# A change to a kernel

A Trainium2 kernel in raw Bass. Each change is traced through the code before it is run; then its result is given, and at the end why.

## The inputs

From the reference program:

~~~python
D_MODEL = 1024
BATCH = 1
SEQ = 1024
DEPTH = 1
HEAD_DIM = 64
RET_HEADS = 8
NSA_Q_HEADS = 8
NSA_KV_HEADS = 2
NSA_GROUP = NSA_Q_HEADS // NSA_KV_HEADS
RET_WIDTH = RET_HEADS * HEAD_DIM
NSA_WIDTH = NSA_Q_HEADS * HEAD_DIM
MIX_WIDTH = RET_WIDTH + NSA_WIDTH
KV_WIDTH = NSA_KV_HEADS * HEAD_DIM
RET_CHUNK = 128
RET_THETA = 10000.0
ROPE_THETA = 500000.0
ROPE_DIM = HEAD_DIM // 4
CMP_BLOCK = 32
CMP_STRIDE = 16
CMP_HIDDEN = 256
SEL_BLOCK = 64
SEL_TOPK = 16
WINDOW = 512
NSA_QBLOCK = 64
N_BRANCH = 3
D_FF = 2816
CONV_WIDTH = 3
PLE_DIM = 256
EPS = 1e-6
IN_SIZES = [RET_WIDTH, RET_WIDTH, RET_WIDTH, RET_WIDTH,
            NSA_WIDTH,
            KV_WIDTH, KV_WIDTH, KV_WIDTH, KV_WIDTH, KV_WIDTH, KV_WIDTH,
            NSA_Q_HEADS * N_BRANCH]
IN_WIDTH = int(sum(IN_SIZES))
IN_SPLITS = [int(v) for v in np.cumsum(IN_SIZES)[:-1]]
kernel_name = 'hymba_retnet_nsa_convffn_ple'
_drawn_inputs = setup_inputs
def setup_inputs(seed: int = 0) -> dict:
    key = jax.random.key(seed)
    ks = jax.random.split(key, 24)
    nrm = lambda k, shape, s: jax.random.normal(k, shape, jnp.float32) * s
    L = DEPTH
    inp = {}
    inp['x'] = nrm(ks[0], (BATCH, SEQ, D_MODEL), 1.0)
    inp['p'] = nrm(ks[1], (DEPTH, BATCH, SEQ, PLE_DIM), 1.0)
    offset = jax.random.randint(ks[2], (BATCH, 1), 0, 4096, dtype=jnp.int32)
    inp['positions'] = offset + jnp.arange(SEQ, dtype=jnp.int32)[None, :]
    inp['norm_mix_w'] = 1.0 + nrm(ks[3], (L, D_MODEL), 0.02)
    inp['w_in'] = nrm(ks[4], (L, D_MODEL, IN_WIDTH), D_MODEL ** -0.5)
    inp['ret_gn_w'] = 1.0 + nrm(ks[5], (L, RET_WIDTH), 0.02)
    inp['cmp_pos'] = nrm(ks[6], (L, CMP_BLOCK, HEAD_DIM), 0.02)
    inp['cmp_k_w1'] = nrm(ks[7], (L, CMP_BLOCK * HEAD_DIM, CMP_HIDDEN), (CMP_BLOCK * HEAD_DIM) ** -0.5)
    inp['cmp_k_w2'] = nrm(ks[8], (L, CMP_HIDDEN, HEAD_DIM), CMP_HIDDEN ** -0.5)
    inp['cmp_v_w1'] = nrm(ks[9], (L, CMP_BLOCK * HEAD_DIM, CMP_HIDDEN), (CMP_BLOCK * HEAD_DIM) ** -0.5)
    inp['cmp_v_w2'] = nrm(ks[10], (L, CMP_HIDDEN, HEAD_DIM), CMP_HIDDEN ** -0.5)
    inp['w_out'] = nrm(ks[11], (L, MIX_WIDTH, D_MODEL), MIX_WIDTH ** -0.5)
    inp['norm_ffn_w'] = 1.0 + nrm(ks[12], (L, D_MODEL), 0.02)
    inp['ffn_w_up'] = nrm(ks[13], (L, D_MODEL, 2 * D_FF), D_MODEL ** -0.5)
    inp['ffn_conv_w'] = nrm(ks[14], (L, CONV_WIDTH, D_FF), CONV_WIDTH ** -0.5)
    inp['ffn_conv_b'] = nrm(ks[15], (L, D_FF), 0.01)
    inp['ffn_w_down'] = nrm(ks[16], (L, D_FF, D_MODEL), D_FF ** -0.5)
    inp['ple_w'] = nrm(ks[17], (L, PLE_DIM, D_MODEL), PLE_DIM ** -0.5)
    inp['ple_gate_w'] = nrm(ks[18], (L, D_MODEL, D_MODEL), D_MODEL ** -0.5)
    inp['final_norm_w'] = 1.0 + nrm(ks[19], (D_MODEL,), 0.02)
    return inp
def setup_inputs(seed=0):
    import zlib
    import numpy as np
    out = dict(_drawn_inputs(seed))
    spreads = {}
    factors = {'norm_mix_w': 3.512,
     'ret_gn_w': 6.956,
     'cmp_pos': 57.99,
     'norm_ffn_w': 11.945,
     'ffn_conv_b': 32.301,
     'final_norm_w': 22.845,
     'p': 8.0,
     'ple_w': 8.0,
     'ple_gate_w': 8.0}
    for name, (base, spread) in spreads.items():
        noise = np.random.default_rng([zlib.crc32(name.encode()), seed]).standard_normal(out[name].shape)
        drawn = base * np.exp(spread * noise) if base else spread * noise
        out[name] = __import__('jax').numpy.asarray(drawn.astype(out[name].dtype))
    for name, factor in factors.items():
        out[name] = (out[name] * factor).astype(out[name].dtype)
    return out
~~~

## The kernel

This version passes the check below. Parts that the changes do not touch are left out, as marked.

~~~python
from contextlib import ExitStack
import numpy as np
import concourse.bass as bass
from concourse import mybir
ALU = mybir.AluOpType
ACT = mybir.ActivationFunctionType
AX_X = mybir.AxisListType.X
F32 = mybir.dt.float32
F32R = mybir.dt.float32r
BF16 = mybir.dt.bfloat16
I32 = mybir.dt.int32
P = 128
S = 1024
D = 1024
NT = S // P
# ... lines 16 to 18 left out
QH = 8
G = 2
RG = QH // G
CMP_BLOCK, CMP_STRIDE, CMP_HID = 32, 16, 256
NCMP = (S - CMP_BLOCK) // CMP_STRIDE + 1
CJ = CMP_BLOCK // 2
WIN_T = 4
# ... lines 26 to 30 left out
SCALE = HD ** -0.5
# ... lines 32 to 40 left out
DBG = {}
C_ID = 0
C_DIAG = C_ID + P
C_FAR = C_DIAG + P
C_CMP = C_FAR + P
C_DT = C_CMP + NT * HD
C_KD = C_DT + RH * P
C_QD = C_KD + RH
# ... lines 49 to 55 stand in the diff
    c[:, C_ID:C_ID + P] = p == f
    c[:, C_DIAG:C_DIAG + P] = np.where(f <= p, 0.0, MASKED)
    c[:, C_FAR:C_FAR + P] = np.where(f > p, 0.0, MASKED)
    n = np.arange(NCMP)[None, None, :]
    t = np.arange(NT)[None, :, None] * P + np.arange(P)[:, None, None]
    cm = np.zeros((P, NT, HD))
    cm[:, :, :NCMP] = np.where(n * CMP_STRIDE + CMP_BLOCK - 1 <= t, 0.0, MASKED)
    c[:, C_CMP:C_CMP + NT * HD] = cm.reshape(P, -1)
    log_g = np.log1p(-np.exp2(-5.0 - np.arange(RH)))
    for h in range(RH):
        c[:, C_DT + h * P:C_DT + (h + 1) * P] = np.where(f >= p, np.exp(np.maximum(f - p, 0) * log_g[h]), 0.0)
        c[:, C_KD + h] = np.exp((P - 1.0 - np.arange(P)) * log_g[h])
        c[:, C_QD + h] = np.exp((np.arange(P) + 1.0) * log_g[h])
        c[:, C_CD + h] = np.exp(P * log_g[h])
# ... lines 70 to 76 stand in the diff
    for _ in range(3):
        m = 2.0 ** (np.floor(np.log2(rest)) - 7)
        parts.append(float(np.floor(rest / m) * m))
        rest -= parts[-1]
    return parts + [float(np.float32(rest))]
class Region:
    def __init__(self, nc, at):
        self.nc, self.at = nc, at
# ... lines 85 to 89 left out
def build(nc, xt, x, pt, pos, cst_d, wmix_d, wffn_d, gnw, w_in, cpos, ck_w1, ck_w2, cv_w1, cv_w2,
          w_out, w_up, conv_d, w_down, ple_w, ple_gw, fnw, out):
    proj_d = nc.dram_tensor("proj_d", [S, 6 * CH + 2 * P], F32, **DBG).ap()
    reto_d = nc.dram_tensor("reto_d", [S, RH * HD], F32, **DBG).ap()
    ctx = ExitStack()
    with ctx:
        def sem(name):
            return ctx.enter_context(nc.semaphore(name))
# ... lines 98 to 101 left out
        cst = base.put("cst", [P, C_N], F32)
        ident_r = base.put("ident_r", [P, P], F32R)
        ident_b = base.put("ident_b", [P, P], BF16)
        masks_b = base.put("masks_b", [P, 2 * P + NT * HD], BF16)
        wmix = base.put("wmix", [P, NK], F32)
        gates = base.put("gates", [P, NT, QH, 3], F32)
        ident_f = cst[:, C_ID:C_ID + P]
        diag_b, far_b = masks_b[:, 0:P], masks_b[:, P:2 * P]
        cmp_b = masks_b[:, 2 * P:].rearrange("p (t n) -> p t n", t=NT)
        START = base.at
        r1 = Region(nc, START)
        xth = r1.put("xth", [P, NK, S], F32R)
        xtl = r1.put("xtl", [P, NK, S], F32R)
# ... lines 115 to 154 left out
        xraw = r.put("xraw", [P, XR, S], F32)
        xsq = r.put("xsq", [P, 2, S], F32)
        xacc = r.put("xacc", [P, S], F32)
# ... lines 158 to 167 left out
        nsah = a.put("nsah", [P, 4, S], F32R)
        nsal = a.put("nsal", [P, 4, S], F32R)
        reth = a.put("reth", [P, 4, S], F32R)
        retl = a.put("retl", [P, 4, S], F32R)
        OUT_AT = a.at
        aks = a.put("aks", [P, 2, G, S], F32R)
        akx = a.put("akx", [P, 2, G, S], F32R)
        av2 = a.put("av2", [P, 2, NT, G, 2 * HD], F32R)
        cks = a.put("cks", [P, G * NCMP + 2], F32R)
        ckx = a.put("ckx", [P, G * NCMP + 2], F32R)
        cv2 = a.put("cv2", [NCMP, G, 2 * HD], F32R)
        aro = a.put("aro", [P, 2, RH * HD], F32)
        PROB_AT = a.at
        NPR = S + (WIN_T + 1) * P + HD
        prob = a.put("prob", [P, 2, RG, NPR], F32)
# ... lines 183 to 187 left out
        aqr = a.put("aqr", [P, 2, RG * HD], F32)
        aq2 = a.put("aq2", [P, RG, 2, HD], F32R)
        aqt = a.put("aqt", [P, 2, 512], F32R)
        comb = a.put("comb", [P, 2, 2 * P], F32)
        mx = a.put("mx", [P, 4, 2], F32)
        nb = a.put("nb", [P, 4, 2], F32)
        den = a.put("den", [P, 4, 2], F32)
        rd = a.put("rd", [P, 4, 2], F32)
        rd2 = a.put("rd2", [P, 4, 2], F32)
# ... lines 197 to 201 left out
        kspl = b.put("kspl", [P, 2, NT, G, 2, HD], F32R)
        b = Region(nc, START)
        cw1 = b.put("cw1", [P, 2, CJ, CMP_HID], F32)
        cb = b.put("cb", [P, 2, CJ, G * NCMP], F32)
        chidT = b.put("chidT", [P, 2, 2, G * NCMP], F32)
        cw2 = b.put("cw2", [P, 2, 2, HD], F32)
        cposb = b.put("cposb", [P, CJ], F32)
        c2 = b.put("c2", [G * NCMP, 2 * HD], F32R)
# ... lines 210 to 221 left out
        hth = f.put("hth", [P, NK, S], F32R)
        htl = f.put("htl", [P, NK, S], F32R)
# ... lines 224 to 232 left out
        gate = f.put("gate", [P, S + 2], F32)
        act_ = f.put("act_", [P, S], F32)
        ffa = f.put("ffa", [P, S], F32)
        ffh = f.put("ffh", [P, 2, S], F32R)
        ffl = f.put("ffl", [P, 2, S], F32R)
# ... lines 238 to 246 left out
        sig = g.put("sig", [P, 2, CH], F32)
        pmul = g.put("pmul", [P, 2, CH], F32)
        ost = g.put("ost", [P, 2, D], F32)
        fwb = g.put("fwb", [P, D], F32)
        fst = g.put("fst", [P, 3, NT], F32)
        assert g.at >= f.at
        gwraw = g.put("gwraw", [P, RR, 2, CH], F32)
# ... lines 254 to 260 stand in the diff
        wh_done, wl_done, w_used = sem("wh_done"), sem("wl_done"), sem("w_used")
        pj_done, act_ev, dve_rd, dve_st = sem("pj_done"), sem("act_ev"), sem("dve_rd"), sem("dve_st")
        copy_ev = sem("copy_ev")
        store_s = sems("store", NST)
        dve_chain = sem("dve_chain")
        rin_s = sems("rin", 4)
        q2h_done, q2l_done, k2h_done, k2l_done = sem("q2h_done"), sem("q2l_done"), sem("k2h_done"), sem("k2l_done")
# ... lines 268 to 286 left out
        def slice_at(s, k):
            c, t = divmod(s, NT)
# ... lines 289 to 304 left out
        kt_done, cb_done, hid_done, gelu_done = sem("kt_done"), sem("cb_done"), sem("hid_done"), sem("gelu_done")
        ck_done, ckh_done, ckl_done, ckt_done, cks_done, ckx_done = (
            sem("ck_done"), sem("ckh_done"), sem("ckl_done"), sem("ckt_done"), sem("cks_done"), sem("ckx_done"))
        kh_done, kl_done, kk_done, aks_done, akx_done, akx2_done = (
            sem("kh_done"), sem("kl_done"), sem("kk_done"), sem("aks_done"), sem("akx_done"), sem("akx2_done"))
        aqr_in, aro_in = sems("aqr_in", 2), sems("aro_in", 2)
        aqh_done, aql_done = sem("aqh_done"), sem("aql_done")
# ... lines 312 to 317 stand in the diff
        hsq_done, hms_done, hrs_done, hs_done = sem("hsq_done"), sem("hms_done"), sem("hrs_done"), sem("hs_done")
        ht_full, ht_h, ht_l = sem("ht_full"), sem("ht_h"), sem("ht_l")
        wu_in, wd_in, taps_in = sems("wu_in", 2), sem("wd_in"), sems("taps_in", 2)
        wuh_done, wul_done, wdh_done, wdl_done = sem("wuh_done"), sem("wul_done"), sem("wdh_done"), sem("wdl_done")
        up_g, up_v, gate_ev, tap_done, conv_done, silu_done = (
            sem("up_g"), sem("up_v"), sem("gate_ev"), sem("tap_done"), sem("conv_done"), sem("silu_done"))
        ffa_done, ffh_done, ffl_done, dn_done, dn_add = sem("ffa_done"), sem("ffh_done"), sem("ffl_done"), sem("dn_done"), sem("dn_add")
# ... lines 325 to 330 left out
        NV = NT * G
        def key_tiles(v):
            t = v // G
            w0 = max(0, t - WIN_T)
            return ([(0, j, j * P, P) for j in range(t + 1)]
                    + [(1, j, S + (j - w0) * P, P) for j in range(w0, t + 1)]
                    + [(2, 0, S + (WIN_T + 1) * P, NCMP)])
        def plan_attention():
            per = 2 * RG
            slots = [[] for _ in range(per * (NV + 1) + 3)]
            for v in range(NV):
# ... lines 342 to 346 left out
                for j in range(n + 2):
                    if j < n:
                        tail.append(("turn_p", v, j))
# ... lines 350 to 353 left out
                slots[base + per - 1].append(("sum", v))
                slots[base + per].append(("combine", v))
                if v + 1 < NV:
                    slots[per * v].append(("split_q", v + 1))
                    slots[per * v + RG].append(("turn_q", v + 1))
            return slots
        slots = plan_attention()
# ... lines 361 to 367 stand in the diff
            same = [st for st in plan if st[0] == "turn_p" and whole(st) == kind]
            for n, st in enumerate(same):
                place_of[st] = n % ring
                freed_by[st] = outs_of[same[n - ring][1:]] + 1 if n >= ring else 0
        turn_list = sorted(turns_of, key=turns_of.get)
        NTR = 3
        def skip(st):
# ... lines 375 to 396 left out
        def _(sp):
            sp.dma_start(cst[:], cst_d).then_inc(cst_in, 16)
            sp.dma_start(wmix[:], wmix_d).then_inc(cst_in, 16)
            sp.dma_start(posi[:], pos).then_inc(cst_in, 16)
            def load_slice(j):
                if j >= RR:
                    sp.wait_ge(wl_done, j - RR + 1)
                c, k = divmod(j, NK)
# ... lines 405 to 438 left out
            def load_q(v):
                if v >= 2:
                    sp.wait_ge(aql_done, v - 1)
                t, g_ = divmod(v, G)
                at = 4 * CH + g_ * RG * HD
                sp.dma_start(aqr[:, v % 2], proj_d[t * P:(t + 1) * P, at:at + RG * HD]).then_inc(aqr_in[v % 2], 16)
# ... lines 445 to 448 left out
            for v in range(NV):
# ... lines 450 to 452 left out
            sp.wait_ge(qk_done, 2 * RG * NV)
            sp.dma_start(h[:], x.rearrange("(t p) d -> p t d", p=P)).then_inc(h_in, 16)
            sp.wait_ge(pv_done, len(outs_of))
            for j in range(2 * NK):
                if j >= RR:
                    sp.wait_ge(owl_done, j - RR + 1)
                half, k = divmod(j, NK)
# ... lines 460 to 480 left out
            for m in range(2 * NP_ + NK):
# ... lines 482 to 486 left out
                else:
                    half, k = divmod(2 * (m - 2 * NP_), NK)
# ... lines 489 to 497 left out
        def _(pool):
# ... lines 499 to 504 left out
            nc.gpsimd.tensor_tensor(rstd[:], ms[:], cst[:, C_HALF:C_HALF + NT], ALU.pow).then_inc(rstd_done, 1)
            def store(s):
                c, t = divmod(s, NT)
# ... lines 508 to 529 left out
            def ret_norm(r):
                pool.wait_ge(var_done, r + 1)
                nc.gpsimd.tensor_tensor(gst[:, 3], gst[:, 2], cst[:, C_HALF:C_HALF + RH], ALU.pow).then_inc(orstd_done, 1)
            def ret_store(r):
                pool.wait_ge(oout_done, r + 1)
                pool.dma_start(reto_d[r * P:(r + 1) * P, :], oout[:].rearrange("p a d -> p (a d)")).then_inc(reto_s, 16)
            def ret_load_next(r):
                ret_load(r + 1)
            table = {16: [(ret_load_next, ())], 36: [(ret_gate, ())], 43: [(ret_norm, ())], 48: [(ret_store, ())]}
            for s in range(NS + 1):
                for k in range(NK):
                    if k == 0 and s >= 1:
                        store(s - 1)
# ... lines 543 to 548 stand in the diff
                    .then_inc(hrs_done, 1)
            for t in range(NT):
                pool.wait_ge(fms_done, t + 1)
                nc.gpsimd.tensor_tensor(fst[:, 2, t:t + 1], fst[:, 1, t:t + 1], cst[:, C_HALF:C_HALF + 1], ALU.pow) \
                    .then_inc(frs_done, 1)
        @block.scalar
        def _(act):
            act.wait_ge(cst_in, 48)
            nc.scalar.activation(ident_r[:], ident_f, ACT.Copy).then_inc(cst_r, 1)
# ... lines 558 to 563 left out
            for k in range(NK):
                act.wait_ge(xt_in[k % XR], 16 * (k // XR + 1))
                nc.scalar.activation(xth[:, k], xraw[:, k % XR], ACT.Copy, scale=wmix[:, k:k + 1]).then_inc(xh_done, 1)
# ... lines 567 to 570 left out
            act.wait_ge(red_done, 1)
            nc.scalar.activation(tab[:, 1], red[:], ACT.Sin).then_inc(sin_done, 1)
            act.wait_ge(red_done, 2)
            nc.scalar.activation(tab[:, 0], red2[:], ACT.Sin).then_inc(sin_done, 1)
            def evac(s):
                c, t = divmod(s, NT)
# ... lines 577 to 583 left out
                if c in (4, 5):
                    nc.scalar.activation(dst, src, ACT.Copy, scale=by).then_inc(copy_ev, 1)
                elif c == 2:
                    nc.scalar.activation(dst, src, ACT.Copy, scale=by).then_inc(act_ev, 1)
                elif c == 3:
                    nc.scalar.activation(dst, src, ACT.Silu, scale=by).then_inc(act_ev, 1)
                else:
                    nc.scalar.activation(dst[:, 0:2 * P], src[:, 0:2 * P], ACT.Copy, scale=by)
                    nc.scalar.activation(gates[:, t].rearrange("p a b -> p (a b)"), src[:, 2 * P:2 * P + 3 * QH],
                                         ACT.Sigmoid, scale=by).then_inc(act_ev, 1)
# ... lines 594 to 663 left out
            gd = lambda ap: ap.rearrange("p t (g d) -> p t g d", g=G)
            for i in range(2):
                nc.scalar.activation(kspl[:, i, :, :, 0], gd(kraw[:, :, 1 + i]), ACT.Copy).then_inc(kh_done, 1)
            for e in range(8):
                br, g_, q4 = e // 4, e // 2 % 2, e % 2
                act.wait_ge(kk_done, e + 1)
                nc.scalar.activation(aks[:, br, g_, q4 * 512:(q4 + 1) * 512], ps[:, 4 + e % 2, :], ACT.Copy).then_inc(aks_done, 1)
                act.wait_ge(aks_done, e + 1)
                nc.scalar.activation(akx[HD:P, br, g_, q4 * 512:(q4 + 1) * 512],
                                     aks[0:HD, br, g_, q4 * 512:(q4 + 1) * 512].bitcast(F32), ACT.Copy).then_inc(akx_done, 1)
# ... lines 674 to 676 left out
            for i in range(2):
                act.wait_ge(hid_done, i + 1)
                nc.scalar.activation(chidT[:, i].rearrange("p b n -> p (b n)"), ps[:, 6 + i, 0:2 * G * NCMP], ACT.Gelu_apprx_tanh) \
                    .then_inc(gelu_done, 1)
            act.wait_ge(ck_done, 1)
            nc.scalar.activation(c2[:, 0:HD], ps[0:G * NCMP, 1, 0:HD], ACT.Copy)
            nc.scalar.activation(cv2[:, :, 0:HD], ps[0:NCMP, 1, P:2 * P].rearrange("p (g d) -> p g d", g=G), ACT.Copy) \
# ... lines 684 to 687 left out
            def q_split_high(st):
# ... lines 689 to 692 left out
                nc.scalar.activation(aq2[:, :, 0], aqr[:, v % 2].rearrange("p (r d) -> p r d", r=RG), ACT.Copy).then_inc(aqh_done, 1)
            def q_turned(st):
                v = st[1]
                act.wait_ge(tr_full, turns_of[st] + 1)
                if v >= 2:
                    act.wait_ge(qk_done, 2 * RG * (v - 1))
                nc.scalar.activation(aqt[:, v % 2], ps[:, turn_bank(st), :], ACT.Copy).then_inc(tr_h, 1)
            def exponentials(v, i):
                n, t = 2 * RG * v + i, v // G
                r_, br = divmod(i, 2)
                act.wait_ge(nb_done, n + 1)
                if v >= 2:
                    act.wait_ge(tr_full, turns_of["turn_p", v - 2, len(key_tiles(v - 2)) - 1] + 1)
                s_, pr = ps[:, 2 * br:2 * br + 2, :].rearrange("p a n -> p (a n)"), prob[:, v % 2, r_]
                m = n % 4
                if br == 0:
                    nc.scalar.activation(pr[:, 0:(t + 1) * P], s_[:, 0:(t + 1) * P], ACT.Exp, bias=nb[:, m, 0:1],
# ... lines 710 to 720 stand in the diff
                act.wait_ge(tr_full, turns_of[st] + 1)
                if freed_by[st]:
                    act.wait_ge(pv_done, freed_by[st])
                to = ptw[0:w, at] if whole(st) else pth[0:w, at]
                nc.scalar.activation(to, ps[0:w, turn_bank(st), :], ACT.Copy).then_inc(tr_h, 1)
            def ret_high(st):
                t = st[1]
                act.wait_ge(tr_full, turns_of[st] + 1)
# ... lines 729 to 739 left out
            def nsa_high(st):
                v = st[1]
                t, g_ = divmod(v, G)
                act.wait_ge(csum_done, v + 1)
                nc.scalar.activation(nsah[:, 2 * g_:2 * g_ + 2, t * P:(t + 1) * P],
# ... lines 745 to 747 left out
            for n, slot in enumerate(slots):
                for st in slot:
                    {"split_q": q_split_high, "turn_q": q_turned, "turn_p": p_high, "turn_ret": ret_high,
                     "sum": swap, "combine": nsa_high}.get(st[0], skip)(st)
                if n < 2 * RG * NV:
                    exponentials(*divmod(n, 2 * RG))
# ... lines 754 to 760 left out
            for n in range(OPS):
# ... lines 762 to 764 left out
                if n >= NT:
                    t = n - NT
                    act.wait_ge(op_add, n + 1)
                    nc.scalar.activation(hs[:, t], h[:, t], ACT.Square, accum_out=hst[:, 0, t:t + 1]).then_inc(hsq_done, 1)
            for e in range(2 * NT):
                t, q = divmod(e, 2)
# ... lines 771 to 784 left out
            def ffn_act(f, u, q, first, last=False):
# ... lines 786 to 790 left out
                nc.scalar.activation(gate[:, 2:S + 2], ps[:, 0:2, :].rearrange("p a n -> p (a n)"), ACT.Copy).then_inc(gate_ev, 1)
# ... lines 792 to 795 left out
                nc.scalar.activation(act_[:], gate[:, 2:S + 2], ACT.Identity, scale=taps[:, u, 2:3],
                                     bias=taps[:, u, 3:4]).then_inc(tap_done, 1)
# ... lines 798 to 820 left out
            def gt_high(e):
                t, q = divmod(e, 2)
# ... lines 823 to 825 left out
            def square_out(t):
# ... lines 827 to 829 left out
                nc.scalar.activation(ost[:, t % 2], h[:, t], ACT.Square, accum_out=fst[:, 0, t:t + 1]).then_inc(fsq_done, 1)
# ... lines 831 to 850 left out
        def _(pe):
# ... lines 852 to 858 left out
            def project(s, k):
                c, t = divmod(s, NT)
# ... lines 861 to 871 left out
                        pe.wait_ge(act_ev, act_steps(u + 1))
                tok = slice(t * P, (t + 1) * P)
                first, last = product(ps[:, s % 2, 0:n], (xth[:, k, tok], xtl[:, k, tok]),
                                      (wh[:, j % RW, 0:n], wl[:, j % RW, 0:n]), k == 0, k == NK - 1)
                if (t == NT - 1 and k > 0) or (t == 0 and k == 0 and s > 0):
                    first.then_inc(w_used, 1)
                if k == NK - 1:
# ... lines 879 to 885 stand in the diff
            def turn_q(r, f):
                n = 2 * r + f
                pe.wait_ge(q2l_done, r + 1)
                if n:
                    pe.wait_ge(qt_done, n)
                for i in range(4):
                    mm = transpose_r(ps[:, 2, i * P:(i + 1) * P], q2[:, 4 * f + i].rearrange("p a d -> p (a d)"))
# ... lines 893 to 917 left out
            def cross(r, f, heads):
# ... lines 919 to 924 left out
                for i in heads:
                    hd = 4 * f + i
                    out = ps[:, 6, hd * HD:(hd + 1) * HD]
                    nc.tensor.matmul(out, qt[:, i], sh[:, hd], start=True, stop=False)
                    mm = nc.tensor.matmul(out, qt[:, i], sl[:, hd], start=False, stop=True)
                if 3 in heads:
                    mm.then_inc(cr_done, 1)
            def state_sum(r, hd):
                if r == NT - 1:
                    return
                if hd == 0:
# ... lines 936 to 939 left out
                _, mm = product(ps[:, 5, hd * HD:(hd + 1) * HD],
                                (kdh[:, hd].rearrange("p a d -> p (a d)"), kdl[:, hd].rearrange("p a d -> p (a d)")),
                                (vh[:, hd], vl[:, hd]), True, True)
                if hd == RH - 1:
                    mm.then_inc(kv_done, 1)
            def intra(r, f, i):
# ... lines 946 to 950 left out
                hd = 4 * f + i
                _, mm = product(ps[:, 7, hd * HD:(hd + 1) * HD], (sth[:, i], stl[:, i]), (vh[:, hd], vl[:, hd]), True, True)
# ... lines 953 to 963 left out
            for hd, at in enumerate((6, 7, 8, 13, 14, 19, 20, 21)):
                table[at].append((state_sum, (hd,)))
            pe.wait_ge(cst_r, 1)
# ... lines 967 to 972 left out
            def transpose_f(out, in_, n=P):
                return nc.tensor.transpose(out, in_, ident_f[0:n, 0:n])
# ... lines 975 to 981 left out
            for e in range(8):
                br, g_, q4 = e // 4, e // 2 % 2, e % 2
                pe.wait_ge(kl_done, 1 + br)
                if e >= 2:
                    pe.wait_ge(aks_done, e - 1)
                for i in range(4):
                    mm = transpose_r(ps[:, 4 + e % 2, i * P:(i + 1) * P],
                                     kspl[:, br, 4 * q4 + i, g_].rearrange("p a d -> p (a d)"))
                mm.then_inc(kk_done, 1)
            for i in range(2):
                pe.wait_ge(comp_in[i], 32)
                pe.wait_ge(cb_done, i + 1)
                for half in range(2):
                    for j in range(CJ):
                        mm = nc.tensor.matmul(ps[:, 6 + i, half * G * NCMP:(half + 1) * G * NCMP],
# ... lines 997 to 1000 left out
            for j in range(2):
                nc.tensor.matmul(ps[0:G * NCMP, 1, 0:HD], chidT[:, 0, j], cw2[:, 0, j], start=(j == 0), stop=(j == 1))
            for g_ in range(G):
                for j in range(2):
                    mm = nc.tensor.matmul(ps[0:NCMP, 1, P + g_ * HD:P + (g_ + 1) * HD],
                                          chidT[:, 1, j, g_ * NCMP:(g_ + 1) * NCMP], cw2[:, 1, j], start=(j == 0), stop=(j == 1))
            mm.then_inc(ck_done, 1)
            pe.wait_ge(ckl_done, 1)
            nc.tensor.transpose(ps[:, 2, 0:G * NCMP].bitcast(F32R), c2[:], ident_r[0:G * NCMP, 0:G * NCMP]).then_inc(ckt_done, 1)
# ... lines 1010 to 1020 left out
            def q_turn(st):
                pe.wait_ge(aql_done, st[1] + 1)
                turn_free(st)
                for i in range(RG):
                    mm = transpose_r(ps[:, turn_bank(st), i * P:(i + 1) * P], aq2[:, i].rearrange("p a d -> p (a d)"))
                mm.then_inc(tr_full, 1)
            def qk(v, i):
                n, (t, g_), (r_, br) = 2 * RG * v + i, divmod(v, G), divmod(i, 2)
                pe.wait_ge(tr_h, turns_of["turn_q", v] + 1)
                if n >= 2:
                    pe.wait_ge(exp_done, n - 1)
                q_ = aqt[:, v % 2, r_ * P:(r_ + 1) * P]
                w0 = 0 if br == 0 else max(0, t - WIN_T)
                width = (t + 1 - w0) * P
                for c in range(0, width, 512):
                    w = min(512, width - c)
                    bank = 2 * br + c // 512
                    at = w0 * P + c
                    nc.tensor.matmul(ps[:, bank, 0:w], q_, aks[:, br, g_, at:at + w], start=True, stop=False)
                    masks = []
                    if br and t >= WIN_T and c == 0:
                        masks.append((0, far_b))
                    if c + w == width:
                        masks.append((w - P, diag_b))
                    mm = nc.tensor.matmul(ps[:, bank, 0:w], q_, akx[:, br, g_, at:at + w], start=False, stop=not masks)
                    for m, (off, mask) in enumerate(masks):
                        mm = nc.tensor.matmul(ps[:, bank, off:off + P], ident_b[:], mask, start=False, stop=(m == len(masks) - 1))
                if br:
                    sc_ = ps[:, 3, P:P + HD]
                    nc.tensor.matmul(sc_, q_, cks[:, g_ * NCMP:g_ * NCMP + HD], start=True, stop=False)
                    nc.tensor.matmul(sc_, q_, ckx[:, g_ * NCMP:g_ * NCMP + HD], start=False, stop=False)
                    mm = nc.tensor.matmul(sc_, ident_b[:], cmp_b[:, t], start=False, stop=True)
                mm.then_inc(qk_done, 1)
            def p_turn(st):
                v, j = st[1:]
                _, _, at, w = key_tiles(v)[j]
                pe.wait_ge(norm_done, 2 * RG * (v + 1))
                turn_free(st)
                for r_ in range(RG):
                    mm = transpose_f(ps[0:w, turn_bank(st), r_ * P:(r_ + 1) * P], prob[:, v % 2, r_, at:at + w])
                mm.then_inc(tr_full, 1)
            def pv(st):
                v, j = st[1:]
                tiles = key_tiles(v)
                br, kt, _, w = tiles[j]
                turn, g_ = ("turn_p", v, j), v % G
# ... lines 1067 to 1073 left out
                vals = cv2[:, g_] if br == 2 else av2[:, br, kt, g_]
# ... lines 1075 to 1091 left out
            for n, slot in enumerate(slots):
                for st in slot:
                    {"turn_q": q_turn, "turn_p": p_turn, "output": pv, "turn_ret": ret_turn}.get(st[0], skip)(st)
                if n + 1 < 2 * RG * NV:
                    qk(*divmod(n + 1, 2 * RG))
            pe.wait_ge(exp_done, 2 * RG * NV)
            pe.wait_ge(tr_l, low_of(len(turn_list)))
            pe.wait_ge(nsal_done, NV)
            for n in range(OPS):
                half, t = divmod(n, NT)
# ... lines 1102 to 1114 left out
            for e in range(2 * NT):
                t, q = divmod(e, 2)
# ... lines 1117 to 1119 left out
                else:
                    pe.wait_ge(csum_done, NV)
# ... lines 1122 to 1140 left out
            def down(f, u, o_, first):
                t, half = divmod(o_, 2)
# ... lines 1143 to 1179 left out
            for n in range(OPS):
                half, t = divmod(n, NT)
# ... lines 1182 to 1201 left out
        def _(dve):
            count = [0]
            def chain(ins):
                count[0] += 1
                ins.then_inc(dve_chain, 1)
                dve.wait_ge(dve_chain, count[0])
            def mark(ins):
                count[0] += 1
                ins.then_inc(dve_chain, 1)
# ... lines 1211 to 1218 stand in the diff
                nc.vector.tensor_tensor(wl[:, j % RW, 0:n], wraw[:, j % RR, 0:n],
                                        wh[:, j % RW, 0:n].bitcast(F32), ALU.subtract).then_inc(wl_done, 1)
            chain(nc.vector.tensor_copy(posf[:], posi[:]))
            chain(nc.vector.tensor_tensor(ang[:], bc(posf[:].rearrange("p (t o) -> p t o", o=1), [P, NT, NA]),
                                          bc(cst[:, C_INV:C_INV + NA].rearrange("p (o a) -> p o a", o=1), [P, NT, NA]),
                                          ALU.mult))
            chain(nc.vector.tensor_scalar(turns[:], ang[:], 1.0 / (2 * np.pi), MAGIC, ALU.mult, ALU.add))
            chain(nc.vector.tensor_scalar(turns[:], turns[:], -MAGIC, None, ALU.add))
            for part in two_pi_parts():
                chain(nc.vector.scalar_tensor_tensor(ang[:], turns[:], -part, ang[:], ALU.mult, ALU.add))
            nc.vector.tensor_scalar(red[:], ang[:], PI_IN, -PI_IN, ALU.min, ALU.max).then_inc(red_done, 1)
            dve.wait_ge(red_done, 1)
            chain(nc.vector.scalar_tensor_tensor(red2[:], red[:], -1.0, red[:], ALU.mult, ALU.max))
            nc.vector.tensor_scalar(red2[:], red2[:], -1.0, np.pi / 2, ALU.mult, ALU.add).then_inc(red_done, 1)
            for k in range(NK):
                dve.wait_ge(xh_done, k + 1)
                nc.vector.scalar_tensor_tensor(xtl[:, k], xraw[:, k % XR], wmix[:, k:k + 1], xth[:, k].bitcast(F32),
                                               ALU.mult, ALU.subtract).then_inc(xl_done, 1)
                split_w(k)
            dve.wait_ge(ss_done, 1)
            nc.vector.tensor_scalar(ms[:], ps[:, 4, 0:NT], 1.0 / D, EPS, ALU.mult, ALU.add).then_inc(ms_done, 1)
            dve.wait_ge(rstd_done, 1)
            dve.wait_ge(sin_done, 2)
            for i in range(2):
                chain(nc.vector.tensor_tensor(tab[:, i], tab[:, i], bc(rstd[:].rearrange("p (t o) -> p t o", o=1), [P, NT, NA]),
                                              ALU.mult))
            chain(nc.vector.tensor_scalar(tab[:, 2:4], tab[:, 0:2], SCALE, None, ALU.mult))
            def rope(s, src, dst, heads, half, cs):
# ... lines 1247 to 1253 left out
                nc.vector.tensor_tensor(A[:, :, 0], x1, wide(cos), ALU.mult)
                nc.vector.tensor_tensor(A[:, :, 1], x2, wide(cos), ALU.mult)
                nc.vector.tensor_tensor(B[:, :, 0], x2, wide(sin), ALU.mult)
                nc.vector.tensor_tensor(B[:, :, 1], x1, wide(sin), ALU.mult).then_inc(dve_rd, 1)
# ... lines 1258 to 1260 left out
            def evac(s):
                c, t = divmod(s, NT)
# ... lines 1263 to 1280 left out
            def per_head(at, n=HD):
                return bc(cst[:, at:at + RH].rearrange("p (a o) -> p a o", o=1), [P, RH, n])
# ... lines 1283 to 1291 left out
            def k_decay(r):
# ... lines 1293 to 1295 left out
                nc.vector.tensor_tensor(kd[:], heads(1), per_head(C_KD), ALU.mult).then_inc(kd_done, 1)
# ... lines 1297 to 1308 left out
            def decay(r, f):
# ... lines 1310 to 1313 left out
                nc.vector.tensor_tensor(sd[:].rearrange("p a d -> p (a d)"), ps[:, 4, :],
                                        cst[:, C_DT + 4 * f * P:C_DT + 4 * (f + 1) * P], ALU.mult).then_inc(sd_done, 1)
# ... lines 1316 to 1319 left out
            def state(r):
# ... lines 1321 to 1326 left out
                else:
                    dve.wait_ge(sl_done, r)
                    chain(nc.vector.tensor_tensor(stt[:], stf[:], per_head(C_CD), ALU.mult))
# ... lines 1330 to 1335 left out
            def o_read(r):
                dve.wait_ge(in_done, 2 * r + 2)
                intra = ps[:, 7, :].rearrange("p (a d) -> p a d", a=RH)
                if r:
                    dve.wait_ge(oout_done, r)
                    dve.wait_ge(cr_done, 2 * r)
                    chain(nc.vector.tensor_tensor(osq[:], ps[:, 6, :].rearrange("p (a d) -> p a d", a=RH),
                                                  per_head(C_QD), ALU.mult))
# ... lines 1344 to 1346 left out
            def o_center(r):
                dve.wait_ge(oread, r + 1)
                chain(nc.vector.reduce_sum(gst[:, 0], oc[:], AX_X))
                chain(nc.vector.tensor_scalar(gst[:, 1], gst[:, 0], 1.0 / HD, None, ALU.mult))
                nc.vector.tensor_tensor(oc[:], oc[:], bc(gst[:, 1].rearrange("p (a o) -> p a o", o=1), [P, RH, HD]),
                                        ALU.subtract).then_inc(osub_done, 1)
            def o_var(r):
                dve.wait_ge(osq_done, r + 1)
                chain(nc.vector.reduce_sum(gst[:, 0], osq[:], AX_X))
                nc.vector.tensor_scalar(gst[:, 2], gst[:, 0], 1.0 / HD, EPS, ALU.mult, ALU.add).then_inc(var_done, 1)
            def o_out(r):
# ... lines 1358 to 1361 left out
                chain(nc.vector.tensor_tensor(oc[:], oc[:], bc(gst[:, 3].rearrange("p (a o) -> p a o", o=1), [P, RH, HD]),
                                              ALU.mult))
                chain(nc.vector.tensor_tensor(oc[:], oc[:], gnb[:].rearrange("p (a d) -> p a d", a=RH), ALU.mult))
                nc.vector.tensor_tensor(oout[:], oc[:], heads(3), ALU.mult).then_inc(oout_done, 1)
# ... lines 1366 to 1380 left out
            gd = lambda ap: ap.rearrange("p t (g d) -> p t g d", g=G)
# ... lines 1382 to 1385 left out
            for i in range(2):
                dve.wait_ge(kt_done, i + 1)
                for g_ in range(G):
                    src = ps[g_ * HD:(g_ + 1) * HD, 2 * i:2 * i + 2, :].rearrange("p a (m b c) -> p (a m) b c", b=8, c=2)
                    for par in range(2):
                        for q in range(2):
                            half = slice(par * HD, (par + 1) * HD)
                            ins = nc.vector.tensor_tensor(
                                cb[half, i, q * 8:(q + 1) * 8, g_ * NCMP:(g_ + 1) * NCMP],
                                src[:, q:q + NCMP, :, par].rearrange("p m b -> p b m"),
                                bc(cposb[half, q * 8:(q + 1) * 8].rearrange("p (b o) -> p b o", o=1), [HD, 8, NCMP]), ALU.add)
                ins.then_inc(cb_done, 1)
            for e in range(8):
                br, g_, q4 = e // 4, e // 2 % 2, e % 2
                dve.wait_ge(aks_done, e + 1)
                nc.vector.tensor_copy(akx[0:HD, br, g_, q4 * 512:(q4 + 1) * 512],
                                      aks[HD:P, br, g_, q4 * 512:(q4 + 1) * 512].bitcast(F32)).then_inc(akx2_done, 1)
# ... lines 1403 to 1406 left out
            low(c2[:, HD:], ps[0:G * NCMP, 1, 0:HD], c2[:, 0:HD])
            low(cv2[:, :, HD:], ps[0:NCMP, 1, P:2 * P].rearrange("p (g d) -> p g d", g=G), cv2[:, :, 0:HD]).then_inc(ckl_done, 1)
            dve.wait_ge(ckt_done, 1)
            nc.vector.memset(cks[:, G * NCMP:].bitcast(F32), 0.0)
            nc.vector.tensor_copy(cks[:, 0:G * NCMP], ps[:, 2, 0:G * NCMP]).then_inc(cks_done, 1)
            def q_split_low(st):
                v = st[1]
                dve.wait_ge(aqh_done, v + 1)
                low(aq2[:, :, 1], aqr[:, v % 2].rearrange("p (r d) -> p r d", r=RG), aq2[:, :, 0]).then_inc(aql_done, 1)
            def row_max(v, i):
                n, t, br = 2 * RG * v + i, v // G, i % 2
                dve.wait_ge(qk_done, n + 1)
                m = n % 4
                s_ = ps[:, 2 * br:2 * br + 2, :].rearrange("p a n -> p (a n)")
# ... lines 1421 to 1455 stand in the diff
                dve.wait_ge(tr_h, turns_of[st] + 1)
                low(ptl[0:w, at], ps[0:w, turn_bank(st), :], pth[0:w, at]).then_inc(tr_l, 1)
            def ret_low(st):
                t = st[1]
                dve.wait_ge(tr_h, turns_of[st] + 1)
                tok = slice(t * P, (t + 1) * P)
                low(retl[:, :, tok], ps[:, turn_bank(st), :].rearrange("p (k n) -> p k n", k=4), reth[:, :, tok]).then_inc(tr_l, 1)
# ... lines 1463 to 1471 left out
            def nsa_low(st):
                v = st[1]
                t, g_ = divmod(v, G)
                c_ = comb[:].rearrange("p c (a n) -> p c a n", a=2)
                dve.wait_ge(nsah_done, v + 1)
                tok = slice(t * P, (t + 1) * P)
                low(nsal[:, 2 * g_:2 * g_ + 2, tok], c_[:, 1], nsah[:, 2 * g_:2 * g_ + 2, tok]).then_inc(nsal_done, 1)
            q_split_low(("split_q", 0))
            for n, slot in enumerate(slots):
# ... lines 1481 to 1496 stand in the diff
                dve.wait_ge(owh_done, j + 1)
                low(owl[:, j % OWR], owraw[:, j % RR], owh[:, j % OWR]).then_inc(owl_done, 1)
            def stream_ms(t):
                dve.wait_ge(hsq_done, t + 1)
                nc.vector.tensor_scalar(hst[:, 1, t:t + 1], hst[:, 0, t:t + 1], 1.0 / D, EPS, ALU.mult, ALU.add).then_inc(hms_done, 1)
            def stream_norm(t):
                dve.wait_ge(hrs_done, t + 1)
                nc.vector.scalar_tensor_tensor(hs[:, t], h[:, t], hst[:, 2, t:t + 1], wfb[:], ALU.mult, ALU.mult).then_inc(hs_done, 1)
# ... lines 1505 to 1507 left out
            for n in range(OPS + 2):
                half, t = divmod(n, NT)
# ... lines 1510 to 1522 left out
            for e in range(2 * NT):
                t, q = divmod(e, 2)
# ... lines 1525 to 1535 left out
            def down_add(f, o_):
                t, half = divmod(o_, 2)
# ... lines 1538 to 1540 left out
            def ffn_dve(f, u, q, first, last=False):
# ... lines 1542 to 1544 left out
                nc.vector.scalar_tensor_tensor(act_[:], gate[:, 1:S + 1], taps[:, u, 1:2], act_[:], ALU.mult, ALU.add).then_inc(conv_mid, 1)
                dve.wait_ge(conv_mid, f + 1)
                nc.vector.scalar_tensor_tensor(act_[:], gate[:, 0:S], taps[:, u, 0:1], act_[:], ALU.mult, ALU.add).then_inc(conv_done, 1)
# ... lines 1548 to 1554 left out
                nc.vector.tensor_tensor(ffa[:], act_[:], ps[:, 2:4, :].rearrange("p a n -> p (a n)"), ALU.mult).then_inc(ffa_done, 1)
# ... lines 1556 to 1574 left out
            def gt_low(e):
                t, q = divmod(e, 2)
# ... lines 1577 to 1580 left out
            def final_ms(t):
                dve.wait_ge(fsq_done, t + 1)
                nc.vector.tensor_scalar(fst[:, 1, t:t + 1], fst[:, 0, t:t + 1], 1.0 / D, EPS, ALU.mult, ALU.add).then_inc(fms_done, 1)
            def final_norm(t):
                dve.wait_ge(frs_done, t + 1)
                nc.vector.scalar_tensor_tensor(ost[:, t % 2], h[:, t], fst[:, 2, t:t + 1], fwb[:], ALU.mult, ALU.mult).then_inc(fin_done, 1)
# ... lines 1587 to 1590 left out
            for n in range(OPS + 3):
                half, t = divmod(n, NT)
# ... lines 1593 to 1598 left out
                if n < OPS:
# ... lines 1600 to 1602 left out
                    nc.vector.tensor_tensor(pmul[:, n % 2], sig[:, n % 2], ps[:, 2 + n % 2, :], ALU.mult).then_inc(pmul_done, 1)
# ... lines 1604 to 1612 left out
def laid_out(i):
# ... lines 1614 to 1618 left out
    kv = lambda n: w[:, o + QH * HD + n * G * HD:o + QH * HD + (n + 1) * G * HD]
    cols = [w[:, n * CH:(n + 1) * CH] for n in range(5)]
    cols.append(np.concatenate([kv(0), kv(2), kv(4), kv(1)], 1))
    cols.append(np.concatenate([kv(3), kv(5), w[:, o + QH * HD + 6 * G * HD:], np.zeros((D, CH - CW[6]), np.float32)], 1))
# ... lines 1623 to 1632 left out
def kernel(**inputs):
# ... lines 1634 to 1640 left out
    out = nc.dram_tensor("out", [S, D], F32, kind="ExternalOutput").ap()
    build(nc, **args, out=out)
    r = run_bass_kernel_spmd(nc, [arrays], core_ids=[0])
    return r.results[0]["out"].reshape(1, S, D)
~~~

## The check

Each version is built for the chip and then run in the instruction-level simulator with its race detector on. The run must end, and the outputs must be finite and agree with the reference within bounds. A version can fail by a data race, a semaphore race, a deadlock, NaN or inf, wrong values, a read of memory that it has not written, or a refusal by the build. The simulator fills memory that was never written with NaN and refuses most reads of bytes that still belong to an earlier tile.

## Change 1, to the kernel above

~~~diff
--- before.py
+++ after.py
@@ -49,7 +49,8 @@
 C_CD = C_QD + RH
 C_INV = C_CD + RH
 C_HALF = C_INV + NA
-C_N = C_HALF + NT
+C_NEG = C_HALF + NT
+C_N = C_NEG + 2
 def constants():
     c = np.zeros((P, C_N), np.float32)
     p, f = np.arange(P)[:, None], np.arange(P)[None, :]
@@ -70,7 +71,8 @@
     for at, half, theta in ((0, ROPE_R, 10000.0), (ROPE_R, ROPE_N, 500000.0)):
         e = -np.arange(half, dtype=np.float32) / np.float32(half)
         c[:, C_INV + at:C_INV + at + half] = np.power(np.float32(theta), e)
-    c[:, C_HALF:] = -0.5
+    c[:, C_HALF:C_NEG] = -0.5
+    c[:, C_NEG:] = -1.0
     return c
 def two_pi_parts():
     rest, parts = 2 * np.pi, []
@@ -254,7 +256,7 @@
         assert g.at <= 229344, g.at
         cst_in = sem("cst_in")
         xt_in, w_in_s = sems("xt_in", XR), sems("w_in", RR)
-        cst_r, cst_m = sem("cst_r"), sem("cst_m")
+        cst_r = sem("cst_r")
         xh_done, sq_done, xl_done = sem("xh_done"), sem("sq_done"), sem("xl_done")
         acc_done, ss_done, ms_done, rstd_done = sem("acc_done"), sem("ss_done"), sem("ms_done"), sem("rstd_done")
         red_done, sin_done = sem("red_done"), sem("sin_done")
@@ -312,6 +314,7 @@
         tr_full, tr_h, tr_l = sem("tr_full"), sem("tr_h"), sem("tr_l")
         qk_done, nb_done, exp_done, norm_done, pv_done = (
             sem("qk_done"), sem("nb_done"), sem("exp_done"), sem("norm_done"), sem("pv_done"))
+        guard_done, inv_done, G0 = red_done, sin_done, 2
         swap_done, csum_done, nsah_done, nsal_done = sem("swap_done"), sem("csum_done"), sem("nsah_done"), sem("nsal_done")
         h_in, wfb_in = sem("h_in"), sem("wfb_in")
         owh_done, owl_done, ow_used, op_done, op_add = sem("owh_done"), sem("owl_done"), sem("ow_used"), sem("op_done"), sem("op_add")
@@ -361,7 +364,7 @@
         plan = [("split_q", 0), ("turn_q", 0)] + [st for slot in slots for st in slot]
         turns_of = {st: n for n, st in enumerate(st for st in plan if st[0].startswith("turn"))}
         def whole(st):
-            return st[0] == "turn_p" and st[2] % 5 in (0, 2)
+            return st[0] == "turn_p" and st[2] % 5 == 0
         outs_of = {(v, j): n for n, (v, j) in enumerate(st[1:] for st in plan if st[0] == "output")}
         place_of, freed_by = {}, {}
         for kind, ring in ((False, NPT), (True, NPW)):
@@ -543,6 +546,31 @@
                     if s * NK + k == RET0 - 4:
                         ret_load(0)
                     ret_slots(s, k, table)
+            def weigh_sum(v, i):
+                n, w = 2 * RG * v + i, 1 + i % 2
+                m = n % 4
+                pool.wait_ge(exp_done, n + 1)
+                nc.gpsimd.tensor_scalar(rd[:, m, 0:w], den[:, m, 0:w], 1e-30, None, ALU.max).then_inc(guard_done, 1)
+                pool.wait_ge(guard_done, G0 + n + 1)
+                nc.gpsimd.tensor_tensor(rd2[:, m, 0:w], rd[:, m, 0:w], cst[:, C_NEG:C_NEG + w], ALU.pow).then_inc(inv_done, 1)
+            def normalize(v, i):
+                n, (t, g_), (r_, br) = 2 * RG * v + i, divmod(v, G), divmod(i, 2)
+                m, hd = n % 4, g_ * RG + r_
+                pool.wait_ge(inv_done, G0 + n + 1)
+                pr = prob[:, v % 2, r_]
+                if br == 0:
+                    p_ = pr[:, 0:(t + 1) * P]
+                    nc.gpsimd.tensor_scalar(p_, p_, rd2[:, m, 0:1], gates[:, t, hd, 1:2], ALU.mult, ALU.mult).then_inc(norm_done, 1)
+                else:
+                    width = (t - max(0, t - WIN_T) + 1) * P
+                    p_ = pr[:, S:S + width]
+                    nc.gpsimd.tensor_scalar(p_, p_, rd2[:, m, 1:2], gates[:, t, hd, 2:3], ALU.mult, ALU.mult)
+                    at = S + (WIN_T + 1) * P
+                    p_ = pr[:, at:at + NCMP]
+                    nc.gpsimd.tensor_scalar(p_, p_, rd2[:, m, 0:1], gates[:, t, hd, 0:1], ALU.mult, ALU.mult).then_inc(norm_done, 1)
+            for n in range(2 * RG * NV):
+                weigh_sum(*divmod(n, 2 * RG))
+                normalize(*divmod(n, 2 * RG))
             for t in range(NT):
                 pool.wait_ge(hms_done, t + 1)
                 nc.gpsimd.tensor_tensor(hst[:, 2, t:t + 1], hst[:, 1, t:t + 1], cst[:, C_HALF:C_HALF + 1], ALU.pow) \
@@ -710,11 +738,11 @@
                                          scale=SCALE, accum_out=den[:, m, 0:1]).then_inc(exp_done, 1)
                 else:
                     w = (t - max(0, t - WIN_T) + 1) * P
-                    nc.scalar.activation(pr[:, S:S + w], s_[:, 0:w], ACT.Exp, bias=nb[:, m, 0:1], scale=SCALE,
-                                         accum_out=den[:, m, 0:1])
+                    nc.scalar.activation(pr[:, S:S + w], s_[:, 0:w], ACT.Exp, bias=nb[:, m, 1:2], scale=SCALE,
+                                         accum_out=den[:, m, 1:2])
                     at = S + (WIN_T + 1) * P
-                    nc.scalar.activation(pr[:, at:at + NCMP], s_[:, 5 * P:5 * P + NCMP], ACT.Exp, bias=nb[:, m, 1:2],
-                                         scale=SCALE, accum_out=den[:, m, 1:2]).then_inc(exp_done, 1)
+                    nc.scalar.activation(pr[:, at:at + NCMP], s_[:, 5 * P:5 * P + NCMP], ACT.Exp, bias=nb[:, m, 0:1],
+                                         scale=SCALE, accum_out=den[:, m, 0:1]).then_inc(exp_done, 1)
             def p_high(st):
                 at = place_of[st]
                 w = key_tiles(st[1])[st[2]][3]
@@ -879,7 +907,7 @@
                     last.then_inc(pj_done, 1)
             def sum_squares():
                 pe.wait_ge(acc_done, NK - 1)
-                pe.wait_ge(cst_m, 1)
+                pe.wait_ge(dve_chain, 1)
                 for t in range(NT):
                     mm = nc.tensor.matmul(ps[:, 4, t:t + 1], xacc[:, t * P:(t + 1) * P], ones[:], start=True, stop=True)
                 mm.then_inc(ss_done, 1)
@@ -1211,8 +1239,8 @@
                 return count[0]
             dve.wait_ge(cst_in, 48)
             chain(nc.vector.memset(ones[:], 1.0))
-            nc.vector.tensor_copy(ident_b[:], ident_f).then_inc(cst_m, 1)
-            nc.vector.tensor_copy(masks_b[:], cst[:, C_DIAG:C_DT]).then_inc(cst_m, 1)
+            nc.vector.tensor_copy(ident_b[:], ident_f)
+            nc.vector.tensor_copy(masks_b[:], cst[:, C_DIAG:C_DT])
             def split_w(j):
                 dve.wait_ge(wh_done, j + 1)
                 n = CW[j // NK]
@@ -1421,35 +1449,12 @@
                 if br == 0:
                     return mark(nc.vector.reduce_max(mx[:, m, 0:1], s_[:, 0:(t + 1) * P], AX_X))
                 w = (t - max(0, t - WIN_T) + 1) * P
-                nc.vector.reduce_max(mx[:, m, 0:1], s_[:, 0:w], AX_X)
-                return mark(nc.vector.reduce_max(mx[:, m, 1:2], s_[:, 5 * P:5 * P + NCMP], AX_X))
+                nc.vector.reduce_max(mx[:, m, 1:2], s_[:, 0:w], AX_X)
+                return mark(nc.vector.reduce_max(mx[:, m, 0:1], s_[:, 5 * P:5 * P + NCMP], AX_X))
             def exp_bias(v, i, maxima):
                 m, w = (2 * RG * v + i) % 4, 1 + i % 2
                 dve.wait_ge(dve_chain, maxima)
                 nc.vector.tensor_scalar(nb[:, m, 0:w], mx[:, m, 0:w], FLOOR, -SCALE, ALU.max, ALU.mult).then_inc(nb_done, 1)
-            def guard_sum(v, i):
-                n, w = 2 * RG * v + i, 1 + i % 2
-                dve.wait_ge(exp_done, n + 1)
-                return mark(nc.vector.tensor_scalar(rd[:, n % 4, 0:w], den[:, n % 4, 0:w], 1e-30, None, ALU.max))
-            def invert_sum(v, i, guarded):
-                m, w = (2 * RG * v + i) % 4, 1 + i % 2
-                dve.wait_ge(dve_chain, guarded)
-                return mark(nc.vector.reciprocal(rd2[:, m, 0:w], rd[:, m, 0:w]))
-            def normalize(v, i, inverted):
-                n, (t, g_), (r_, br) = 2 * RG * v + i, divmod(v, G), divmod(i, 2)
-                m, hd = n % 4, g_ * RG + r_
-                dve.wait_ge(dve_chain, inverted)
-                pr = prob[:, v % 2, r_]
-                if br == 0:
-                    p_ = pr[:, 0:(t + 1) * P]
-                    nc.vector.tensor_scalar(p_, p_, rd2[:, m, 0:1], gates[:, t, hd, 1:2], ALU.mult, ALU.mult).then_inc(norm_done, 1)
-                else:
-                    width = (t - max(0, t - WIN_T) + 1) * P
-                    p_ = pr[:, S:S + width]
-                    nc.vector.tensor_scalar(p_, p_, rd2[:, m, 0:1], gates[:, t, hd, 2:3], ALU.mult, ALU.mult)
-                    at = S + (WIN_T + 1) * P
-                    p_ = pr[:, at:at + NCMP]
-                    nc.vector.tensor_scalar(p_, p_, rd2[:, m, 1:2], gates[:, t, hd, 0:1], ALU.mult, ALU.mult).then_inc(norm_done, 1)
             def p_low(st):
                 at = place_of[st]
                 w = key_tiles(st[1])[st[2]][3]
@@ -1481,16 +1486,9 @@
                 lows = [st for st in slot if st[0] in ("turn_p", "turn_ret") and not whole(st)]
                 if n < 2 * RG * NV:
                     maxima = row_max(*divmod(n, 2 * RG))
-                if 0 < n <= 2 * RG * NV:
-                    guarded = guard_sum(*divmod(n - 1, 2 * RG))
-                if n < 2 * RG * NV:
                     exp_bias(*divmod(n, 2 * RG), maxima)
-                if 0 < n <= 2 * RG * NV:
-                    inverted = invert_sum(*divmod(n - 1, 2 * RG), guarded)
                 for st in lows:
                     {"turn_p": p_low, "turn_ret": ret_low}[st[0]](st)
-                if 0 < n <= 2 * RG * NV:
-                    normalize(*divmod(n - 1, 2 * RG), inverted)
                 for st in slot:
                     {"split_q": q_split_low, "sum": add_parts, "combine": nsa_low}.get(st[0], skip)(st)
             def ow_low(j):
~~~

### Trace

1. The diff, hunk by hunk.
   - Constants: `C_NEG` adds two columns of `cst`, and `C_N` grows by 2.
   - `constants()`: -0.5 now stops at `C_NEG`, and -1.0 fills the two new columns.
   - `cst_m` is dropped from the semaphores.
   - `guard_done, inv_done, G0 = red_done, sin_done, 2`: two old semaphores get a second use.
   - `whole`: `% 5 in (0, 2)` becomes `% 5 == 0`, which touches `ptw`, `pth`, `ptl` and the rings.
   - Pool: `weigh_sum` and `normalize` are added over `den`, `rd`, `rd2`, `gates` and `prob`.
   - ScalarE: for `br == 1`, the columns of `nb` and `den` are exchanged.
   - PE `sum_squares`: waits for `dve_chain` at 1.
   - DVE: the `cst_m` increments go.
   - DVE: `mx` columns are exchanged, and `guard_sum`, `invert_sum` and `normalize` are removed together with their calls.

2. Constants and space. `cst` grows by 2 fp32, 8 bytes per partition, and `START` follows. The limit line is `g.at <= 229344`; the total cannot be formed from the printed lines, and the growth is small. Of the reads, `C_HALF:C_HALF + NT` ends at `C_NEG`, and `C_HALF:C_HALF + RH` has `RH` = 8 heads (the eight `state_sum` entries), the same width as NT = 8. `C_NEG:C_NEG + w` with w of 1 or 2 stays inside the two columns filled with -1.0. All arrive by the load on `cst_in`.

3. `cst_m`. Does `sum_squares` still see `ones`? `chain(nc.vector.memset(ones[:], 1.0))` is the first chained instruction, so `dve_chain` >= 1 means that memset completed. `ident_b` and `masks_b` now carry no increment. PE reads them in `qk`, whose `aks` and query operands arrive through much later DVE results. The DVE queue is strict FIFO, and chained instructions that signal stand behind both copies. Closed.

4. Reused semaphores. `red_done` gets 1 from `red` and 1 from `red2`; `sin_done` gets 2 from ScalarE. Could a Pool increment satisfy an early wait? The first Pool increment follows `pool.wait_ge(exp_done, 1)`. That exponential comes after ScalarE's waits on `red_done` 1 and 2 and its two sines, and it waits for `nb_done`, which DVE raises after its own waits on `red_done` 1 and `sin_done` 2. So both stand at 2, and Pool waits for 3 at n = 0, 4 at n = 1, and 66 + 64 = 130 at most for the 128 steps (2 x 4 x 16): n = 127 waits for 130. Only Pool increments there. No stray increment.

5. Exchanged columns, `br == 1`. `mx` 1 is the window and 0 the compressed branch. `nb` follows elementwise. The window activation uses `nb` 1 and `den` 1; the compressed one uses `nb` 0 and `den` 0. Pool scales the window by `rd2` 1 with gate 2, and the compressed part by `rd2` 0 with gate 0. The pairs agree.

6. Pool operands. All are SBUF, none PSUM, which the Trainium skill's GPSIMD page requires. `ALU.pow` on Pool is already the form of `rstd`. The value max(den, 1e-30) to the power -1 is finite. The page warns that consecutive Pool instructions are no barrier between cores; here each partition is read by the core that wrote it, and waits on `guard_done` and `inv_done` stand between the small steps anyway. The window multiply carries no increment, but the compressed one behind it does, on the same per-core FIFO.

7. `whole`. For n tiles, j = 0 and 5 remain whole; 2 and 7 become split. `place_of` and `freed_by` are recomputed per ring, so a reused place waits for the output that last read it. Could the longer run 1,2,3,4 stall? `p_high` waits for an output of an earlier tile, and that output needs earlier highs and lows. The slot lines between 342 and 353 are partly left out, so the exact placement of outputs is not visible; nothing printed makes a cycle.

8. `prob`. ScalarE rewrites `prob[:, v % 2]` at v + 2 after `tr_full` of the last `turn_p` of v. That turn waits for `norm_done` at 8(v + 1), which Pool now raises. At v = 0 this means `norm_done` 8. Ordered through Pool and PE.

9. `den`. Which readers and writers share a column? It has four places, `m = n % 4`. ScalarE step 4 writes `den[:, 0, 0:1]`, the bytes step 0 wrote and `weigh_sum(0, 0)` reads on Pool. What orders that read before step 4's write?
   - ScalarE in `exponentials(0, 4)` waits `nb_done` >= 5; the `tr_full` wait is guarded by `v >= 2` and does not apply.
   - DVE raises the fifth `nb_done` in `exp_bias(0, 4)`, after `row_max(0, 4)`, which waits `qk_done` >= 5.
   - PE's `qk(0, 4)` waits `exp_done` >= 3 and `tr_h`.
   None of these depends on a Pool increment.

10. What did the removed block give? Previously DVE ran `guard_sum(n - 1)` ahead of `exp_bias(n)`. `nb_done` 2 therefore stood behind the read of `den` place 0, and step 4, waiting for 5, stood behind it as well. With `guard_sum` on Pool, that order is gone: Pool raises `red_done`, `sin_done` and `norm_done`, and in these lines only PE's `p_turn` waits on the last, at multiples of 8.

11. Could `p_turn` order it by another road? Its first wait is for `norm_done` >= 8, so it needs `normalize` of step 7, which needs `exp_done` 8. It cannot precede step 4's exponential, or that exponential would wait on itself. So for v = 0 no path through PE can put Pool's step 0 read before ScalarE's step 4 write. The same holds for steps 1, 2, 3 against 5, 6, 7, and, at the middle and last v, for 8v + 0..3 against 8v + 4..7.

12. Can they really meet? Pool does two small instructions and one or two in-place multiplies per step, up to 1024 columns, each step in series. ScalarE is free to run on. A Pool lag of four steps puts a newer sum under an older one's scale.

13. Neighbouring buffers. `nb` place 0 is rewritten by `exp_bias` of step 4, behind `qk_done` 5, hence `exp_done` 3: ScalarE has read step 0's. `rd` and `rd2` are touched only by Pool, and its waits on `guard_done` and `inv_done` stand between the uses of a place.

14. Weighing. Semaphore reuse, columns, operands and rings close on the printed lines. The unordered pair is Pool's read of `den[:, m, 0:w]` in `weigh_sum` and ScalarE's `accum_out=den[...]` four steps later, present on every schedule as a missing order. Wrong values would only be its consequence. The forecast is a data race.

Verdict before the run: it fails with a data race (chance of passing: 6 in 100).

### Result

The version failed with a data race.

~~~text
RaceCondition: Single-core race (core 0)
WRITE(den_120) without proper synchronization with prior op READ(den_120) which is Pool instruction #118, but this WRITE is only synchronized with Pool instructions through #114.
Prior Instruction I-784 :  PL TensorScalarPtr wait:S[exp_done]>=1 out=[dt.float32@rd_121_set:[[8, 128], [1, 1]]] in=[dt.float32@den_120_set:[[8, 128], [1, 1]], 0.000000000000000000000000000001] op0=AluOpType.max reverse0=False op1=AluOpType.bypass reverse1=False apply_transpose=False is_tensor_scalar_addr=False is_scalar_tensor_tensor=False is_tensor_tensor_scan=False negate_second_output=False  update:S[red_done]++1
Current Instruction I-2379 : ACT Activation wait:S[nb_done]>=5 out=[dt.float32@prob_110_set+3456:[[13824, 128], [1, 128]], dt.float32@den_120_set:[[8, 128], [1, 1]]] in=[dt.float32@ps_set:[[4096, 128], [1, 128]], dt.float32@nb_119_set:[[8, 128], [1, 1]], 0.125, 0] func=ActivationFunctionType.Exp  update:S[exp_done]++1
~~~

## Trying a fix

Step 9 found this fault. The message's READ is `weigh_sum(0, 0)` on Pool, wait `exp_done` 1; its WRITE is `exponentials(0, 4)`, wait `nb_done` 5. Step n of ScalarE has to wait for `guard_done` of step n - 4, `G0 + n - 3`.

~~~diff
--- before.py
+++ after.py
@@ -730,4 +730,6 @@
                 r_, br = divmod(i, 2)
                 act.wait_ge(nb_done, n + 1)
+                if n >= 4:
+                    act.wait_ge(guard_done, G0 + n - 3)
                 if v >= 2:
                     act.wait_ge(tr_full, turns_of["turn_p", v - 2, len(key_tiles(v - 2)) - 1] + 1)
~~~

At n = 4 ScalarE waits for `red_done` 3, raised by the very read in the message; both columns of every later step follow. No cycle arises: Pool's step n - 4 needs only `exp_done` n - 3 and its own increments. No space is added. What remains is a second fault hidden behind the first, chiefly in the rings recomputed by `whole`, whose sizes are not printed; that risk looks moderate. Chance of passing: 83 in 100.

The patched version passed the check.

The patched version passed in the simulator and was not run on a chip. The wait cures the fault: it holds each ScalarE step from 4 on behind Pool's read of the same `den` place, and adds no more order than that reuse needs. It gives up ScalarE's freedom to write a place that Pool has not yet read. The second fault that the forecast feared in the rings did not show.

## Why change 1 failed

The Trainium skill's "Trainium Architecture" page says that engines synchronise only through semaphores and that unsynced concurrent access to the same memory is a real hazard. Reusing a place that another engine reads therefore needs a wait that leads back to that read. Before the change, DVE's program order, with the reader ahead of `exp_bias`, supplied that link. A chip could give Pool a newer sum whenever it lags four steps (not run).

The trace in hindsight. The forecast was right, and steps 9 to 11 decided it.

Step 7 leaves out places: "j = 0 and 5 remain whole; 2 and 7 become split". With t = 7 there are 8 + 5 + 1 = 14 tiles, so j = 10 also stays whole and j = 12 also becomes split. The finding does not depend on it.

The other recounted numbers hold: 128 steps, a last wait of 130, `exp_done` 3, `norm_done` 8.

Step 7 rested on left-out slot lines and step 2 on an unformed space total. Step 14 therefore says too much where it lets the rings close on the printed lines: their sizes `NPT` and `NPW` are not printed either. The patched version keeps both changes, so the build settles the space total, and the run settles the rings in the simulator only. It also keeps the semaphore reuse of step 4. The trace named no second fault, and the run showed none.

To carry over. When a reader of a rotating buffer moves to another engine, check whether the writer's wait for a free place used to be implied by the old engine's program order, and trace the writer's waits one full ring ahead.
